# A change to a kernel

A Trainium2 kernel in Tile. Each change is traced through the code before it is run; then its result is given, and at the end why.

## The inputs

From the reference program:

~~~python
D_MODEL = 2048
BATCH = 1
SEQ = 512
DEPTH = 1
MEM_LEN = 256
HEAD_DIM = 64
A_WIDTH = 3 * D_MODEL // 8
A_HEADS = A_WIDTH // HEAD_DIM
A_PATTERNS = ((128, 1), (512, 4), (2048, 16))
B_WIDTH = D_MODEL // 4
B_HEADS = B_WIDTH // HEAD_DIM
BLOCK_Q = 128
C_HEADS = 4
C_VW = 3 * D_MODEL // 8
C_DV = C_VW // C_HEADS
C_DK = C_DV // 2
C_KW = C_HEADS * C_DK
C_GATE_RANK = 16
C_GATE_TAU = 16.0
C_CHUNK = 64
MIX_WIDTH = A_WIDTH + B_WIDTH + C_VW
PROJ_SPLITS = (A_WIDTH, A_WIDTH, A_WIDTH, B_WIDTH, B_WIDTH, B_WIDTH, B_HEADS, C_KW, C_KW, C_VW, C_VW, C_GATE_RANK)
PROJ_WIDTH = sum(PROJ_SPLITS)
CROSS_HEADS = 4
CROSS_DH = 128
CROSS_WIDTH = CROSS_HEADS * CROSS_DH
D_FF = ((8 * D_MODEL // 3 + 127) // 128) * 128
CONV_W = 3
REL_BUCKETS = 32
REL_MAX_DIST = 2048
EPS = 1e-6
kernel_name = 'hybrid_dilated_fox_gla_block'
_drawn_inputs = setup_inputs
def setup_inputs(seed: int = 0) -> dict:
    key = jax.random.key(seed)
    ks = jax.random.split(key, 21)
    def nrm(k, shape, scale):
        return jax.random.normal(k, shape, jnp.float32) * scale
    def gain(k, shape):
        return 1.0 + 0.05 * jax.random.normal(k, shape, jnp.float32)
    return {
        'x': nrm(ks[0], (BATCH, SEQ, D_MODEL), 1.0),
        'mem': nrm(ks[1], (BATCH, MEM_LEN, D_MODEL), 1.0),
        'rel_table': nrm(ks[2], (REL_BUCKETS, A_HEADS), 0.5),
        'mem_norm': gain(ks[3], (D_MODEL,)),
        'norm_final': gain(ks[4], (D_MODEL,)),
        'norm_mix': gain(ks[5], (DEPTH, D_MODEL)),
        'w_in': nrm(ks[6], (DEPTH, D_MODEL, PROJ_WIDTH), D_MODEL ** -0.5),
        'f_bias': 3.0 + nrm(ks[7], (DEPTH, B_HEADS), 0.1),
        'c_gate_w2': nrm(ks[8], (DEPTH, C_GATE_RANK, C_KW), C_GATE_RANK ** -0.5),
        'c_gate_b': nrm(ks[9], (DEPTH, C_KW), 0.1),
        'c_norm': gain(ks[10], (DEPTH, C_DV)),
        'w_out': nrm(ks[11], (DEPTH, MIX_WIDTH, D_MODEL), MIX_WIDTH ** -0.5),
        'norm_cross': gain(ks[12], (DEPTH, D_MODEL)),
        'w_cq': nrm(ks[13], (DEPTH, D_MODEL, CROSS_WIDTH), D_MODEL ** -0.5),
        'w_ckv': nrm(ks[14], (DEPTH, D_MODEL, 2 * CROSS_WIDTH), D_MODEL ** -0.5),
        'w_co': nrm(ks[15], (DEPTH, CROSS_WIDTH, D_MODEL), CROSS_WIDTH ** -0.5),
        'norm_ffn': gain(ks[16], (DEPTH, D_MODEL)),
        'w_up': nrm(ks[17], (DEPTH, D_MODEL, 2 * D_FF), D_MODEL ** -0.5),
        'conv_w': nrm(ks[18], (DEPTH, CONV_W, D_FF), CONV_W ** -0.5),
        'conv_b': nrm(ks[19], (DEPTH, D_FF), 0.02),
        'w_down': nrm(ks[20], (DEPTH, D_FF, D_MODEL), D_FF ** -0.5),
    }
def setup_inputs(seed=0):
    import zlib
    import numpy as np
    out = dict(_drawn_inputs(seed))
    spreads = {}
    factors = {'mem_norm': 7.73,
     'f_bias': 54.48,
     'c_gate_b': 3.45,
     'c_norm': 2.95,
     'norm_cross': 8.0,
     'conv_b': 36.901,
     'norm_ffn': 8.0}
    for name, (base, spread) in spreads.items():
        noise = np.random.default_rng([zlib.crc32(name.encode()), seed]).standard_normal(out[name].shape)
        drawn = base * np.exp(spread * noise) if base else spread * noise
        out[name] = __import__('jax').numpy.asarray(drawn.astype(out[name].dtype))
    for name, factor in factors.items():
        out[name] = (out[name] * factor).astype(out[name].dtype)
    return out
~~~

## The kernel

This version passes the check below. Parts that the changes do not touch are left out, as marked.

~~~python
import math
from collections import deque
from contextlib import ExitStack
import numpy as np
import concourse.bacc as bacc
import concourse.bass as bass
import concourse.tile as tile
from concourse import mybir
from concourse.bass_utils import run_bass_kernel_spmd
F32 = mybir.dt.float32
F32R = mybir.dt.float32r
I32 = mybir.dt.int32
AF = mybir.ActivationFunctionType
ALU = mybir.AluOpType
AX = mybir.AxisListType
P = 128
D = 2048
KT = D // P
S = 512
NT = S // P
MEM = 256
MT = MEM // P
EPS = 1e-6
DH = 64
A_HEADS = 12
B_HEADS = 8
A_PAIRS = A_HEADS // 2
B_PAIRS = B_HEADS // 2
C_HEADS = 4
# ... lines 30 to 35 stand in the diff
D_FF = 5504
FT = D_FF // P
HT = S // 2
NP = KT // 2
FK = 3
FP = (FT - FK) // 2
FC = ((0, 6), (6, 13), (13, 20))
GROUPS = 7
G_ORDER = (1, 2, 4, 5, 6, 3, 7)
ADDED = (5, 6, 4, 7)
SHIFT = 8
NV = KT // 4
UP_ORDER = (1, 5, 2, 6, 3, 4, 7)
LEVELS = (64, 32, 16, 8, 4, 2, 1)
A_PATTERNS = ((128, 1), (512, 4), (2048, 16))
REL_BUCKETS = 32
REL_MAX_DIST = 2048
NEG = -1e30
COL = (0, 512, 896, 1152)
PAR = 2
PTB = 4
WR = 5
WS = 5
QB = 1
W_G = 4
# ... lines 61 to 80 left out
G0 = 3 * P + B_HEADS + RANK
GX = 640
# ... lines 83 to 91 left out
def _units_pair(w, c0, c1):
    a = w.reshape(w.shape[0] // 256, 2, P, w.shape[1])
    parts = [a[:, i][:, :, c] for c, i in ((c0, 0), (c1, 0), (c1, 1), (c0, 1))]
    return np.stack([x.transpose(1, 0, 2).reshape(P, -1) for x in parts])
# ... lines 96 to 107 left out
def _t5_bucket(dist):
    max_exact = REL_BUCKETS // 2
    d = np.maximum(dist, 1).astype(np.float32)
    large = max_exact + (np.log(d / max_exact) / math.log(REL_MAX_DIST / max_exact)
                         * (REL_BUCKETS - max_exact)).astype(np.int32)
    return np.where(dist < max_exact, dist, np.minimum(large, REL_BUCKETS - 1)).astype(np.int32)
def _constants():
    f = np.float32
    d = 511 - np.arange(GX)
    count = np.zeros(GX, np.int64)
    for window, dil in A_PATTERNS:
        count += (d >= 0) & (d % dil == 0) & (d <= window)
    onehot = np.zeros((REL_BUCKETS, GX), f)
    ok = count > 0
    onehot[_t5_bucket(np.maximum(d, 0))[ok], np.arange(GX)[ok]] = 1.0
    lnm = np.full(GX, NEG, f)
    lnm[ok] = np.log(count[ok].astype(np.float64)).astype(f)
    lnm = np.repeat(lnm[None], A_HEADS, 0)
# ... lines 126 to 134 left out
    smask = np.ones((C_DK, S), f)
    smask[:, ::P] = 0.0
    return {
        "c_ident": np.eye(P, dtype=f), "c_onehot": onehot, "c_lnm": lnm, "c_tri": tri,
        "c_lmask": lmask, "c_smask": smask,
    }
def _pack(inp):
# ... lines 142 to 148 left out
    a["gains"] = np.concatenate([v.reshape(KT, P).T for v in vecs], axis=1)
# ... lines 150 to 153 left out
    a["w_qkc"] = _units_out(w_in, np.concatenate([heads_c(O_QC), heads_c(O_KC)]))
# ... lines 155 to 171 left out
    a["w_up"] = np.concatenate([_units_pair(w_up, slice(P * t, P * (t + 1)), slice(D_FF + P * t, D_FF + P * (t + 1)))
# ... lines 173 to 180 left out
    a["f_bias"] = f["f_bias"].reshape(B_HEADS, 1)
    a["rel_table"] = f["rel_table"]
    a["c_w2"] = f["c_gate_w2"][0]
    a["c_gb"] = f["c_gate_b"][0].reshape(C_HEADS, C_DK).T
    cn = f["c_norm"][0]
    a["c_nrm"] = np.concatenate([cn, cn, cn, cn]).reshape(6, P).T
    a.update(_constants())
    return {k: np.ascontiguousarray(v) for k, v in a.items()}
def _view(t, off, dims):
    return bass.AP(t.tensor, t.offset + off, [list(t.ap[0])] + [list(d) for d in dims])
class _Trunk:
    def __init__(self, tc, es, d, out):
        self.tc, self.es, self.nc, self.d, self.out = tc, es, tc.nc, d, out
        nc = tc.nc
        self.con = es.enter_context(tc.tile_pool(name="con", bufs=1))
        self.wp = es.enter_context(tc.tile_pool(name="wp", bufs=1))
        self.mc = es.enter_context(tc.tile_pool(name="mc", bufs=1))
        self.ps = es.enter_context(tc.tile_pool(name="ps", bufs=1, space=bass.MemoryType.PSUM))
        self.dr = es.enter_context(tc.tile_pool(name="dr", bufs=1, space=bass.MemoryType.DRAM))
        edge = es.enter_context(tc.tile_pool(name="edge", bufs=1, side="right"))
        edge.tile([P, 8], F32, name="edge")
        self.es_xp = ExitStack()
        self.xp = self.pool(self.es_xp, "xp", "right")
        self.bg = deque()
        self.credit = self.rate = 0
# ... lines 206 to 214 stand in the diff
        for _ in range(WARM):
            nc.tensor.matmul(warm[:, :P], self.ones, self.ones, start=True, stop=True)
        self.eps = con.tile([P, 1], F32, name="eps")
        nc.gpsimd.memset(self.eps, EPS)
        self.onesr = con.tile([P, P], F32R, name="onesr")
        nc.scalar.activation(self.onesr, self.ones, AF.Copy)
        self.mhalf = con.tile([P, 16], F32, name="mhalf")
        nc.gpsimd.memset(self.mhalf, -0.5)
        self.conv = con.tile([P, 4 * FT], F32, name="conv")
        self.tri = con.tile([P, P], F32, name="tri")
    def pool(self, es, name, side):
        return es.enter_context(self.tc.tile_pool(name=name, bufs=1, side=side, reuse_waits="tile"))
    def stream(self, k):
        pool = self.mc if k < 6 else self.mab
        return pool.tile([P, S], F32, name="str", tag="str", bufs=6 if k < 6 else 10)
    def advance(self, n):
        while n >= 1 and self.bg:
            for g in list(self.bg)[:PAR]:
                if n < 1:
# ... lines 234 to 246 left out
    def behind(self):
        return self.tc.issue_after(self.last.ins)
    def acc(self):
        return self.ps.tile([P, S], F32, name="acc", tag="acc", bufs=4)
    def pst(self, tag):
        return self.ps.tile([P, S], F32, name="ps" + tag, tag="att", bufs=4)
    def gain(self, i, k):
        return self.gains[:, i * KT + k:i * KT + k + 1]
# ... lines 255 to 258 left out
    def split(self, src, n=S):
        nc = self.nc
        hi, lo = self.xslot(n)
        nc.scalar.activation(hi, src, AF.Copy)
        nc.vector.tensor_tensor(lo, src, hi.bitcast(F32), op=ALU.subtract)
        return hi, lo
    def split_to(self, hi, lo, src, g):
        self.nc.scalar.activation(hi, src, AF.Copy, scale=g)
        self.nc.vector.scalar_tensor_tensor(lo, src, g, hi.bitcast(F32), op0=ALU.mult, op1=ALU.subtract)
        return hi, lo
    def split_weights(self, r):
        nc, n = self.nc, r.shape[-1]
        hi = self.wp.tile([P, n], F32R, name="whi", tag="whi", bufs=WS, padded_shape=[P, 512])
        lo = self.wp.tile([P, n], F32R, name="wlo", tag="wlo", bufs=WS, padded_shape=[P, 512])
        nc.scalar.activation(hi, r, AF.Copy)
        nc.vector.tensor_tensor(lo, r, hi.bitcast(F32), op=ALU.subtract)
        return hi, lo
    def split_gain(self, src, g, n=S):
        return self.split_to(*self.xslot(n), src, g)
    def weights(self, src, pieces=1, keep=False, between=None):
        nc = self.nc
        n = src.shape[-1]
        raw = self.wp.tile([P, n], F32, name="wraw", tag="wraw", bufs=WR, padded_shape=[P, 1024])
        for i in range(pieces):
            c = slice(i * n // pieces, (i + 1) * n // pieces)
            nc.sync.dma_start(out=raw[:, c], in_=src[:, c])
            if between and i == 0:
                between()
        parts = []
        for i in range(2):
            r = raw[:, i * n // 2:(i + 1) * n // 2]
# ... lines 290 to 292 left out
                hi = self.wp.tile([P, n // 2], F32R, name="whi", tag="whi", bufs=WS, padded_shape=[P, 512])
                lo = self.wp.tile([P, n // 2], F32R, name="wlo", tag="wlo", bufs=WS, padded_shape=[P, 512])
            nc.scalar.activation(hi, r, AF.Copy)
            nc.vector.tensor_tensor(lo, r, hi.bitcast(F32), op=ALU.subtract)
            parts.append((hi, lo))
        def get(off, w):
            h, o = divmod(off, n // 2)
            return parts[h][0][:, o:o + w], parts[h][1][:, o:o + w]
# ... lines 301 to 308 left out
    def out_units(self, src, nt, xs, evac, n=S):
        box = {}
        halves = len(xs) // 8
        def unit(half):
            if half == 0:
                box["ps"] = self.acc()
            w = self.weights(src[nt * halves + half])
            for kk in range(8):
                k = half * 8 + kk
                wh, wl = w(kk * P, P)
                self.mm3(box["ps"][:, :n], wh, wl, xs[k][0], xs[k][1], k == 0, k == len(xs) - 1)
                if kk == 3:
                    self.tick()
            if half == halves - 1:
                evac(box["ps"])
        return [lambda h=h: unit(h) for h in range(halves)]
    def nat_units(self, src, u0, xs, tiles, evac, pieces=False, bank=None):
        box = {}
        def unit(u):
            if u == 0:
                box["ps"] = [(bank or self.acc)() for _ in range(tiles)]
# ... lines 330 to 332 left out
            for t in range(tiles):
                for kk in range(2):
                    k = 2 * u + kk
                    wh, wl = w(kk * n, n)
                    tt = slice(t * P, (t + 1) * P)
                    xh, xl = xs(k)
# ... lines 339 to 341 left out
                    self.last = self.nc.tensor.matmul(o, xl[:, tt], wh, start=False, stop=(k == KT - 1))
# ... lines 343 to 347 left out
    def run(self, units, n=0):
        self.rate = n / 2
        for u in units:
            u()
            self.tick()
        self.rate = 0
    def stats(self, parts, n, name, pool=None):
        nc = self.nc
        tl = n // P
        ss = self.pst("T")
        for t in range(tl):
            for i, a in enumerate(parts):
                nc.tensor.matmul(ss[:, t:t + 1], a[:, t * P:(t + 1) * P], self.ones[:, 0:1],
                                 start=(i == 0), stop=(i == len(parts) - 1))
        rs = self.con.tile([P, tl], F32, name="rs" + name)
        nc.vector.tensor_scalar(rs, ss[:, :tl], 1.0 / D, EPS, op0=ALU.mult, op1=ALU.add)
        nc.gpsimd.tensor_tensor(rs, rs, self.mhalf[:, :tl], op=ALU.pow)
        def spread():
            bc = self.pst("T")
            for t in range(tl):
                dg = self.con.tile([P, P], F32, name="diag", tag="diag", bufs=2)
                nc.vector.tensor_scalar(dg, self.ident, rs[:, t:t + 1], None, op0=ALU.mult)
                nc.tensor.matmul(bc[:, t * P:(t + 1) * P], self.ones, dg, start=True, stop=True)
            big = (pool or self.con).tile([P, n], F32, name="R", tag="R", bufs=1)
            nc.scalar.activation(big, bc[:, :n], AF.Copy)
            return big
        return rs, spread
    def rms(self, parts, n, R, after=None, eps=EPS):
        ss = self.sums_of(parts, n)
        self.log_table(after or self.high)
        self.root(ss, n, R, *parts, eps=eps)
        return R
    def sums_of(self, parts, n):
        nc = self.nc
        ss = self.pst("T")[:, :n]
        for i, a in enumerate(parts):
            hi = self.wp.tile([P, n], F32R, name="shi", tag="whi", bufs=WS, padded_shape=[P, 512])
            lo = self.wp.tile([P, n], F32R, name="slo", tag="wlo", bufs=WS, padded_shape=[P, 512])
            self.high = nc.scalar.activation(hi, a, AF.Copy)
            nc.vector.tensor_tensor(lo, a, hi.bitcast(F32), op=ALU.subtract)
            with self.behind():
                nc.tensor.matmul(ss, self.onesr, hi, start=(i == 0), stop=False)
                nc.tensor.matmul(ss, self.onesr, lo, start=False, stop=(i == len(parts) - 1))
# ... lines 391 to 394 left out
    def root(self, ss, n, R, r, u, eps=EPS):
# ... lines 396 to 400 left out
        nc.vector.scalar_tensor_tensor(R, u, 1.5, r, op0=ALU.add, op1=ALU.mult)
    def pretile(self, shape, i):
        return self.pre.tile(shape, F32, name="ls%d" % i, tag="ls%d" % i, bufs=1, padded_shape=[shape[0], GX])
    def neg_log_sigmoid(self, z, shape):
        nc = self.nc
        p = shape[0]
        def t(i):
            return self.pretile(shape, i)
        mn, e, u, w = t(0), t(1), t(2), t(3)
        nc.vector.tensor_scalar(mn, z, 0.0, None, op0=ALU.min)
        nc.vector.scalar_tensor_tensor(e, mn, 2.0, z, op0=ALU.mult, op1=ALU.subtract)
        nc.scalar.activation(e, e, AF.Exp)
        nc.vector.tensor_scalar(u, e, 1.0, None, op0=ALU.add)
        nc.vector.scalar_tensor_tensor(w, u, 1.0, e, op0=ALU.subtract, op1=ALU.subtract)
        nc.scalar.activation(u, u, AF.Ln)
        nc.vector.tensor_tensor(w, w, mn, op=ALU.add)
        nc.vector.tensor_tensor(u, u, w, op=ALU.subtract)
        return u
    def attend(self, qf, kf, e, vv, bias_of, head, mix):
        nc, ab = self.nc, self.ab
        a = slice(DH * e, DH * e + DH)
        o = slice(DH - DH * e, 2 * DH - DH * e)
# ... lines 423 to 425 left out
        nc.scalar.activation(qs[a], qf[a], AF.Copy)
        nc.scalar.activation(kh[a], kf[a], AF.Copy)
        nc.scalar.activation(kh[o], kf[a], AF.Copy)
        nc.vector.tensor_tensor(qs[o], qf[a], qs[a].bitcast(F32), op=ALU.subtract)
        nc.vector.tensor_tensor(kl[a], kf[a], kh[a].bitcast(F32), op=ALU.subtract)
        nc.scalar.activation(kl[o], kl[a].bitcast(F32), AF.Copy)
        yield
        pth = ab.tile([P, 1280], F32R, name="pth", tag="pth", bufs=PB)
        ptl = ab.tile([P, 1280], F32R, name="ptl", tag="ptl", bufs=PB)
        nm = ab.tile([P, NT], F32, name="nm", tag="nm", bufs=3)
        sm = ab.tile([P, NT], F32, name="sm", tag="sm", bufs=3)
        pts = {}
        bias = bias_of(head)
        def scores(t):
            n = P * (t + 1)
            sc = self.pst("S")
            tt = slice(t * P, n)
            with self.behind():
# ... lines 444 to 450 left out
        def turn(t):
            n, pt = P * (t + 1), pts[t]
            tp = self.pst("T")
            with self.behind():
                for b in range(t + 1):
                    nc.tensor.transpose(tp[:, b * P:(b + 1) * P], pt[:, b * P:(b + 1) * P], self.ident)
            for b, step in ((0, 384), (2, 128)):
                m = min(t + 1 - b, 2)
                if m > 0:
# ... lines 460 to 462 left out
                    tv = tp[:, b * P:(b + m) * P].rearrange("p (b c) -> p b c", c=P)
                    nc.scalar.activation(hv, tv, AF.Copy)
                    nc.vector.tensor_tensor(lv, tv, hv.bitcast(F32), op=ALU.subtract)
        for f, t in ((scores, 0), (scores, 1), (turn, 0), (scores, 2), (turn, 1), (scores, 3), (turn, 2), (turn, 3)):
            f(t)
            yield
        po = self.pst("O")
        for b in range(NT):
            n = S - b * P
            st = vv[:, b, P * e:P * (e + 1)]
            with self.behind():
                nc.tensor.matmul(po[:, b * P:], st, pth[:, COL[b]:COL[b] + n], start=(b == 0), stop=False)
                nc.tensor.matmul(po[:, b * P:], st, ptl[:, COL[b]:COL[b] + n], start=False, stop=(b == NT - 1))
        tmp = ab.tile([P, S], F32, name="ot", tag="pt", bufs=PTB)
        nc.scalar.activation(tmp[a], po[o], AF.Copy)
        nc.vector.tensor_tensor(mix[a], po[a], tmp[a], op=ALU.add)
        yield
    def bias_a(self, h):
        nc = self.nc
        m = self.ab.tile([P, S], F32, name="ba", tag="ba", bufs=2)
        src = bass.AP(self.skew.tensor, self.skew.offset + h * P * GX + P - 1, [[GX - 1, P], [1, S]])
        nc.scalar.dma_start(out=m, in_=src)
        return lambda t: m[:, 384 - P * t:]
    def bias_b(self, h):
# ... lines 487 to 489 left out
        def get(t):
            b = self.ab.tile([P, P * (t + 1)], F32, name="bb", tag="pt", bufs=PTB, padded_shape=[P, S])
            ci = self.cnat[:, t, h:h + 1]
            if t:
                nc.vector.tensor_scalar(b[:, :P * t], cb[:, :P * t], ci, None, op0=ALU.subtract)
            nc.vector.scalar_tensor_tensor(b[:, P * t:], cb[:, P * t:P * (t + 1)], ci, self.tri,
                                           op0=ALU.subtract, op1=ALU.add)
            return b
        return get
    def qk_units(self, src, p, group, xs):
        box = {}
        def evac_q(ps):
            box["q"] = self.ab.tile([P, S], F32, name="qf", tag="qf", bufs=QB)
            self.nc.vector.scalar_tensor_tensor(box["q"], ps, DH ** -0.5, self.R, op0=ALU.mult, op1=ALU.mult)
        def evac_k(ps):
            box["k"] = self.ab.tile([P, S], F32, name="kf", tag="kf", bufs=QB)
            self.nc.vector.tensor_tensor(box["k"], ps, self.R, op=ALU.mult)
            mi = p if group == "a" else A_PAIRS + p
            self.mix[mi] = self.stream(6)
            for e in range(2):
                self.bg.append(self.attend(box["q"], box["k"], e, self.vv[group][p],
                                           self.bias_a if group == "a" else self.bias_b, 2 * p + e, self.mix[mi]))
        return self.out_units(src, 2 * p, xs, evac_q) + self.out_units(src, 2 * p + 1, xs, evac_k)
    def evac_v(self, t, ps, group, p0, pn):
        nc = self.nc
        for i in range(pn):
            if t == 0:
                self.vv[group][p0 + i] = self.vvp.tile([P, NT, 2 * P], F32R, name="vv", tag="vv", bufs=6)
            vv = self.vv[group][p0 + i]
            src = ps[:, i * P:(i + 1) * P].rearrange("p (e c) -> p e c", c=DH)
            base = vv[:, t, 0:1]
            hi = _view(base, 0, [[192, 2], [1, DH]])
            lo = _view(base, DH, [[DH, 2], [1, DH]])
            rs = self.rs[:, t:t + 1]
            nc.scalar.activation(hi, src, AF.Copy, scale=rs)
            nc.vector.scalar_tensor_tensor(lo, src, rs, hi.bitcast(F32), op0=ALU.mult, op1=ALU.subtract)
# ... lines 526 to 546 stand in the diff
            n = self.neg_log_sigmoid(zs, [C_DK, S])
            nc.vector.tensor_tensor_scan(self.gb[h], sm, n, 0.0, ALU.mult, ALU.add)
            yield
    def forget(self):
        nc, gl = self.nc, self.pre
        fb = self.con.tile([B_HEADS, 1], F32, name="fb")
        nc.scalar.dma_start(out=fb, in_=self.d["f_bias"])
        tp = self.pst("T")
        for t in range(NT):
            nc.tensor.transpose(tp[:B_HEADS, t * P:(t + 1) * P], self.fg[:, t, :B_HEADS], self.ident)
        z = gl.tile([B_HEADS, S], F32, name="fz", tag="zs", bufs=1)
        nc.vector.tensor_scalar(z, tp[:B_HEADS, :], fb, None, op0=ALU.add)
        n = self.neg_log_sigmoid(z, [B_HEADS, S])
        one = gl.tile([B_HEADS, S], F32, name="fone", tag="zs", bufs=1)
        nc.gpsimd.memset(one, 1.0)
        cn = gl.tile([B_HEADS, S], F32, name="cn")
        nc.vector.tensor_tensor_scan(cn, one, n, 0.0, ALU.mult, ALU.add)
        self.cdr = self.dr.tile([B_HEADS, S], F32, name="cdr")
# ... lines 565 to 588 stand in the diff
        self.skew = self.dr.tile([A_HEADS, P, GX], F32, name="skew")
        nc.scalar.dma_start(out=self.skew, in_=bass.AP(self.grev.tensor, self.grev.offset,
                                                       [[GX, A_HEADS], [0, P], [1, GX]]))
        yield
    def gla(self):
        nc, gl = self.nc, self.core
        lm = gl.tile([P, len(LEVELS) * 64 + P], I32, name="lmask")
        nc.scalar.dma_start(out=lm, in_=self.d["c_lmask"])
        nrm = gl.tile([P, 6], F32, name="cnrm")
        nc.scalar.dma_start(out=nrm, in_=self.d["c_nrm"])
        on = [self.gv[:, c, :] for c in range(NT)]
        ss = gl.tile([P, NT, C_HEADS], F32, name="oss")
        def w(name, shape=(C_DK, S), bufs=1):
            return gl.tile(list(shape), F32, name=name, tag=name, bufs=bufs)
        ke = gl.tile([C_DK, S], F32, name="ke")
        nc.gpsimd.memset(ke, 0.0)
        for h in range(C_HEADS):
            q, k, b = self.gq[h], self.gk[h], self.gb[h]
            at = w("at", (P, NT, P), 1)
            nc.gpsimd.memset(at, 0.0)
            for li, s in enumerate(LEVELS):
# ... lines 610 to 613 left out
                refb = ref.broadcast_to([C_DK, nb, s]) if s > 1 else ref
                e = w("e", (C_DK, 2, S // 2), 2)
                e0 = e[:, 0, :].rearrange("p (n s) -> p n s", s=s)
                e1 = e[:, 1, :].rearrange("p (n s) -> p n s", s=s)
                qe = w("qe", (C_DK, S // 2), 2)
                nc.vector.tensor_tensor(e0, refb, cut(b, 1), op=ALU.subtract)
                if s > 1:
                    nc.vector.tensor_tensor(e1, cut(b, 0), refb, op=ALU.subtract)
# ... lines 622 to 628 left out
                yield
                sc = self.pst("S")
                with self.behind():
                    for c in range(NT):
# ... lines 633 to 636 left out
                sv = sc[:, :256].rearrange("p (c n s) -> p c n s", c=NT, s=s)
                for c in range(NT):
                    nc.vector.copy_predicated(av[:, c], mv, sv[:, c])
                yield
            sc = self.pst("S")
            for c in range(NT):
                cc = slice(c * P, (c + 1) * P)
                nc.tensor.matmul(sc[:, cc], k[:, cc], q[:, cc], start=True, stop=True)
            mv = lm[:, len(LEVELS) * 64:].unsqueeze(1).broadcast_to([P, NT, P])
            nc.vector.copy_predicated(at, mv, sc.rearrange("p (c i) -> p c i", c=NT))
# ... lines 647 to 650 left out
            kx = w("kx", (C_DK, 3, P))
            b4 = b.rearrange("p (c i) -> p c i", c=NT)
            nc.vector.tensor_tensor(kx, b4[:, 0:3, :], b4[:, 0:3, P - 1:P].broadcast_to([C_DK, 3, P]),
                                    op=ALU.subtract)
            nc.scalar.activation(kx, kx, AF.Exp, scale=1.0 / TAU)
            nc.gpsimd.tensor_tensor(kx, kx, k.rearrange("p (c i) -> p c i", c=NT)[:, 0:3, :], op=ALU.mult)
            yield
            tp = self.pst("T")
            for c in range(3):
                nc.tensor.transpose(tp[:, c * C_DK:(c + 1) * C_DK], kx[:, c, :], self.ident[:C_DK, :C_DK])
            kn = w("kn", (P, 3 * C_DK))
            nc.scalar.activation(kn, tp[:, :3 * C_DK], AF.Copy)
            yield
            hv = slice(h * C_DV, (h + 1) * C_DV)
            st = None
            for c in range(NT):
                cc = slice(c * P, (c + 1) * P)
# ... lines 668 to 671 left out
                if c < NT - 1:
                    up = self.pst("T")
                    nc.tensor.matmul(up[:C_DK, :C_DV], kn[:, c * C_DK:(c + 1) * C_DK], self.gv[:, c, hv],
                                     start=True, stop=True)
                    sn = w("st", (C_DK, C_DV), 2)
                    if c == 0:
                        nc.vector.tensor_copy(sn, up[:C_DK, :C_DV])
                    else:
                        nc.vector.scalar_tensor_tensor(sn, st, eb[:, (c + 1) * P - 1:(c + 1) * P], up[:C_DK, :C_DV],
                                                       op0=ALU.mult, op1=ALU.add)
                    st = sn
                last = nc.scalar.activation(on[c][:, hv], o[:, :C_DV], AF.Copy)
                jk = w("jk", (P, C_DV))
                nc.scalar.activation(jk, o[:, :C_DV], AF.Square, accum_out=ss[:, c, h:h + 1])
                yield
# ... lines 687 to 689 left out
        for c in range(NT):
            for h in range(C_HEADS):
                hv = slice(h * C_DV, (h + 1) * C_DV)
                nc.vector.tensor_scalar(on[c][:, hv], on[c][:, hv], ss[:, c, h:h + 1], None, op0=ALU.mult)
            yield
# ... lines 695 to 698 left out
        for m in range(6):
            mx = self.mix[10 + m]
            tp = self.pst("T")
            for c in range(NT):
                nc.tensor.transpose(tp[:, c * P:(c + 1) * P], on[c][:, m * P:(m + 1) * P], self.ident)
            nc.vector.scalar_tensor_tensor(mx, tp, nrm[:, m:m + 1], mx, op0=ALU.mult, op1=ALU.mult)
            yield
    def mixer(self):
        nc, d, tc = self.nc, self.d, self.tc
        self.mix = {}
        self.vv = {"a": {}, "b": {}}
        es_vv, es_gl, es_ab = ExitStack(), ExitStack(), ExitStack()
        es_pre, es_core = ExitStack(), ExitStack()
        self.es_kv, self.es_mp = ExitStack(), ExitStack()
        self.vvp = self.pool(es_vv, "vvp", "right")
        gl = self.pool(es_gl, "gl", "right")
        self.pre = self.pool(es_pre, "pre", "right")
        self.fg = gl.tile([P, NT, B_HEADS + RANK], F32, name="fg")
        self.gq, self.gk, self.gb = [], [], []
        for h in range(C_HEADS):
            for g, n in ((self.gq, "gq"), (self.gk, "gk"), (self.gb, "gb")):
                g.append(gl.tile([C_DK, S], F32, name=n + str(h)))
        self.gv = gl.tile([P, NT, C_HEADS * C_DV], F32, name="gv")
        xs = {}
        parts = [self.pretile([P, S], i) for i in range(2)]
        def xtile(k):
            if k not in xs:
                raw = self.raw_tile(d["xT"], k, S, k == 0)
# ... lines 727 to 734 stand in the diff
            nc.scalar.activation(self.fg[:, t, :], ps[:, 384:G0], AF.Copy, scale=self.rs[:, t:t + 1])
        self.run(self.nat_units(d["w_first"], 0, xtile, NT, evac_first, True))
        nc.scalar.dma_start(out=self.tri, in_=d["c_tri"])
        nc.scalar.dma_start(out=self.conv, in_=d["conv"])
        xl = [xs[k] for k in range(KT)]
        def evac_c(dst, scale, j):
            def f(ps):
                for rows, o, h in ((96, 0, j), (32, 96, 3)):
                    src = ps[o:o + rows]
                    dv = dst[h] if h < 3 else dst[3][32 * j:32 * j + 32]
                    r = self.R[o:o + rows]
                    if scale is None:
                        nc.vector.tensor_tensor(dv, src, r, op=ALU.mult)
                    else:
                        nc.vector.scalar_tensor_tensor(dv, src, scale, r, op0=ALU.mult, op1=ALU.mult)
            return f
# ... lines 751 to 759 stand in the diff
                                     scale=self.rs[:, t:t + 1])
            self.run(self.nat_units(d["w_vc"], 8 * i, lambda k: xl[k], NT, evac_vc), W_V)
        self.flush()
        es_pre.close()
        self.core = self.pool(es_core, "core", "right")
        self.bg.append(self.gla())
        for m in range(6):
            def evac_r(ps, m=m):
                self.mix[10 + m] = self.stream(0)
                nc.vector.tensor_tensor(self.mix[10 + m], ps, self.R, op=ALU.mult)
            self.run(self.out_units(d["w_rc"], m, xl, evac_r), W_R)
        self.run(self.nat_units(d["w_va"], 0, lambda k: xl[k], NT, lambda t, ps: self.evac_v(t, ps, "a", 3, 3)), W_VA)
        self.flush()
        es_core.close()
        es_gl.close()
        self.mab = self.pool(self.es, "mab", "left")
        self.ab = self.pool(es_ab, "ab", "right")
        for p in range(A_PAIRS):
            self.run(self.qk_units(d["w_qka"], p, "a", xl), W_A)
        self.run(self.nat_units(d["w_vb"], 0, lambda k: xl[k], NT, lambda t, ps: self.evac_v(t, ps, "b", 0, 4)), W_VB)
        for p in range(B_PAIRS):
            self.run(self.qk_units(d["w_qkb"], p, "b", xl), W_B)
# ... lines 782 to 798 left out
        units = [self.out_units(d["w_o"], n, Lazy(), evac_o(n)) for n in range(KT)]
        self.rate = W_O / 2
        for n in range(4):
            units[n][0]()
# ... lines 803 to 809 left out
        for n in range(4):
            units[n][1]()
        mem = self.memory()
        for n in range(4, KT):
            for u in units[n]:
# ... lines 815 to 819 left out
    def memory(self):
        nc, mp = self.nc, self.mp
        parts = [mp.tile([P, MEM], F32, name="msq%d" % i) for i in range(2)]
        self.mem = []
        for k in range(KT):
# ... lines 825 to 827 left out
            raw = four[:, k % 4, :]
            hi = mp.tile([P, MEM], F32R, name="mhi%d" % k)
            lo = mp.tile([P, MEM], F32R, name="mlo%d" % k)
            self.mem.append(self.split_to(hi, lo, raw, self.gain(4, k)))
            self.square(k, raw, parts, lambda n: mp.tile([P, n], F32, name="msqt", tag="msqt", bufs=2))
            if k % 4 == 3:
                yield
        self.mrs, spread = self.stats(parts, MEM, "m", mp)
        yield
        self.mR = spread()
        yield
    def resid(self, dt, ps, prev, sqs, tmp=None):
        nc = self.nc
        x1 = self.stream(dt) if prev is None else prev
        if prev is None:
            nc.vector.tensor_tensor(x1, ps, self.raw_tile(self.d["xT"], dt, S), op=ALU.add)
            self.x1[dt] = x1
        else:
            nc.vector.tensor_tensor(x1, ps, x1, op=ALU.add)
        if sqs is not None:
            self.square(dt, x1, sqs, tmp)
    def raw_tile(self, src, k, n, split=False):
        per = 1024 // n
# ... lines 851 to 858 stand in the diff
    def square(self, dt, x, sqs, tmp):
        nc = self.nc
        if dt < 2:
            nc.gpsimd.tensor_tensor(sqs[dt], x, x, op=ALU.mult)
        else:
            n = x.shape[-1]
            sq = tmp(n)
            nc.scalar.activation(sq, x, AF.Square)
            eng = nc.vector if dt % 2 else nc.gpsimd
            added = eng.tensor_tensor(sqs[dt % 2], sqs[dt % 2], sq, op=ALU.add)
            if eng is nc.gpsimd:
                self.pooled = added
    def cross(self):
        nc, d, tc = self.nc, self.d, self.tc
        es = ExitStack()
        kv, mp = self.kv, self.mp
        kh, kl = {}, {}
        def evac_k(h):
            def f(ps):
# ... lines 878 to 881 left out
                nc.scalar.activation(kh[h], kf, AF.Copy)
                nc.vector.tensor_tensor(kl[h], kf, kh[h].bitcast(F32), op=ALU.subtract)
# ... lines 884 to 888 left out
        first = [u for h in range(X_HEADS) for u in self.out_units(d["w_ck"], h, self.mem, evac_k(h), MEM)]
# ... lines 890 to 894 left out
        for i, u in enumerate(first):
            more((i >= H0) + (i >= H1))
            u()
            if i == ST:
                R = self.rms(self.sqs, S, self.con.tile([P, S], F32, name="R", tag="R"))
# ... lines 900 to 905 left out
        def head(h, qf, t0, tn):
# ... lines 907 to 909 left out
            nc.scalar.activation(qh, qf, AF.Copy)
            nc.vector.tensor_tensor(ql, qf, qh.bitcast(F32), op=ALU.subtract)
            pth = cx.tile([P, MT, n], F32R, name="cpth", tag="cpth", bufs=2, padded_shape=[P, MT, S])
            ptl = cx.tile([P, MT, n], F32R, name="cptl", tag="cptl", bufs=2, padded_shape=[P, MT, S])
            nm = cx.tile([P, NT], F32, name="cnm", tag="cnm", bufs=2)
            sm = cx.tile([P, NT], F32, name="csm", tag="csm", bufs=2)
            yield
            pts = {}
            def scores(t):
                sc = self.pst("S")
                with self.behind():
# ... lines 921 to 927 left out
            def turn(t):
                tp = self.pst("T")
                with self.behind():
                    for b in range(MT):
                        nc.tensor.transpose(tp[:, b * P:(b + 1) * P], pts[t][:, b * P:(b + 1) * P], self.ident)
                tt = slice(t * P, (t + 1) * P)
                tv = tp[:, :MEM].rearrange("p (b c) -> p b c", c=P)
                nc.scalar.activation(pth[:, :, tt], tv, AF.Copy)
                nc.vector.tensor_tensor(ptl[:, :, tt], tv, pth[:, :, tt].bitcast(F32), op=ALU.subtract)
            for t in range(tn):
                scores(t)
                yield
                if t >= XL:
                    turn(t - XL)
                    yield
            for t in range(max(tn - XL, 0), tn):
                turn(t)
                yield
            po = self.pst("O")
            hc = slice(h * X_DH, (h + 1) * X_DH)
            with self.behind():
# ... lines 949 to 951 left out
            tk = slice(t0 * P, (t0 + tn) * P)
            if t0 == 0:
                oT[h] = (ox.tile([P, S], F32R, name="coh%d" % h), ox.tile([P, S], F32R, name="col%d" % h))
            nc.scalar.activation(oT[h][0][:, tk], po[:, :n], AF.Copy)
            nc.vector.tensor_tensor(oT[h][1][:, tk], po[:, :n], oT[h][0][:, tk].bitcast(F32), op=ALU.subtract)
            yield
        def evac_q(h, t0, tn):
            tk = slice(t0 * P, (t0 + tn) * P)
            def f(ps):
                qf = cx.tile([P, tn * P], F32, name="cqf", tag="cqf", bufs=2, padded_shape=[P, S])
                nc.vector.scalar_tensor_tensor(qf, ps[:, :tn * P], X_DH ** -0.5, R[:, tk], op0=ALU.mult, op1=ALU.mult)
# ... lines 963 to 965 left out
        for h in range(X_HEADS - 1):
            self.run(self.out_units(d["w_cq"], h, hs, evac_q(h, 0, NT)), W_X)
# ... lines 968 to 970 left out
        for t0 in (0, NT // 2):
            tk = slice(t0 * P, (t0 + NT // 2) * P)
# ... lines 973 to 978 left out
            evac_q(h, t0, NT // 2)(ps)
# ... lines 980 to 988 left out
        slots = [(j, v) for j in UP_ORDER for v in range(NV)]
# ... lines 990 to 1039 left out
        nc.scalar.activation(s1, pa, AF.Copy)
        w2 = self.halves(raws[0])
        part(2)
        self.product(2, w2, pe, True, True)
# ... lines 1044 to 1046 left out
        nc.scalar.activation(s5, pc, AF.Copy)
# ... lines 1048 to 1069 left out
    def down_sums(self):
        d = self.d
        self.two, self.last_sums = {}, []
        for c, (p0, p1) in enumerate(FC):
            mid = (p0 + p1) // 2
            for k0, k1 in ((p0, mid), (mid, p1)):
                t = self.dr.tile([(k1 - k0) * P, 1024], F32, name="two%d" % k0)
# ... lines 1077 to 1079 left out
                for k in range(k0, k1):
                    self.two[k] = t[(k - k0) * P:(k - k0 + 1) * P]
# ... lines 1082 to 1087 left out
        src = {1: w[0], 2: w[3], 3: w[2]}
# ... lines 1089 to 1097 left out
    def token_sums(self, v, tmp, place):
        nc = self.nc
        y = []
        for e in range(2):
            t = tmp.tile([P, 2, S], F32, name="y%d" % e, tag="y%d" % e, bufs=2 - e)
            for i in range(2):
                k = 4 * v + 2 * i + e
                nc.scalar.activation(t[:, i, :], self.x1[k], AF.Copy, scale=self.gain(2, k))
# ... lines 1106 to 1109 left out
        src = {1: a11, 2: a12, 4: a22, 5: sa, 6: sb, 3: sb, 7: sa}
        made = {5: (a22, a21, ALU.subtract), 6: (sa, a11, ALU.add), 3: (sb, a12, ALU.subtract),
                7: (a21, a11, ALU.subtract)}
        def part(j):
# ... lines 1114 to 1116 left out
            nc.scalar.activation(th, src[j], AF.Copy)
            nc.vector.tensor_tensor(tl, src[j], th.bitcast(F32), op=ALU.subtract)
# ... lines 1119 to 1123 left out
            t = self.wp.tile([P, 1024], F32, name="wraw", tag="wraw", bufs=WR)
# ... lines 1125 to 1128 left out
    def product(self, j, parts, ps, start, stop):
        for i in range(NP):
            th, tl = parts[i // 4]
            c = slice(i % 4 * P, (i % 4 + 1) * P)
            sh, sl = self.sums[j, i // 2]
            m = slice(i % 2 * HT, (i % 2 + 1) * HT)
            self.mm3(ps, th[:, c], tl[:, c], sh[:, m], sl[:, m], start and i == 0, stop and i == NP - 1, more=True)
    def up(self):
# ... lines 1137 to 1143 left out
        lo, hi = slice(0, HT), slice(HT, S)
        self.R = self.con.tile([P, S], F32, name="R", tag="R")
# ... lines 1146 to 1151 left out
        def one(f):
# ... lines 1153 to 1157 left out
            else:
# ... lines 1159 to 1166 left out
                nc.scalar.activation(s1, pa, AF.Copy)
                tt(b11, b11, b12, ALU.add)
                if f == 1:
                    self.root(self.ss, S, self.R, *self.sqs)
                    for v, t in zip(self.inv, (lo, hi)):
                        nc.vector.scalar_tensor_tensor(v, self.ss[:, t], D * EPS, self.R[:, t],
# ... lines 1173 to 1175 left out
                nc.scalar.activation(s5, pc, AF.Copy)
                self.product(2, self.halves(b21), pa, False, True)
                nc.scalar.activation(val[:, lo], pa, AF.Copy)
                tt(b11, b11, b22, ALU.add)
                self.product(6, self.halves(b11), pb, True, True)
            tt(u2, s1, pb, ALU.subtract)
# ... lines 1182 to 1201 left out
            tt(u3, s1, pb, ALU.subtract)
# ... lines 1203 to 1212 left out
        def gate(f, gp, val):
            nc.vector.scalar_tensor_tensor(gp[:, 2:], gp[:, 2:], -1.0, self.R, op0=ALU.mult, op1=ALU.mult)
# ... lines 1215 to 1227 left out
            else:
# ... lines 1229 to 1231 left out
                tt(q0[:, lo], c[:, hi], a[:, hi], ALU.subtract)
                tt(q0[:, hi], q0[:, lo], a[:, lo], ALU.add)
                tt(q1[:, lo], q0[:, hi], c[:, lo], ALU.subtract)
                tt(q1[:, hi], a[:, hi], a[:, lo], ALU.subtract)
# ... lines 1236 to 1242 left out
        return self.wp.tile([P, 1024], F32, name="wraw", tag="wraw", bufs=WR)
    def gated(self, k, tiles):
        parts = []
        for t in tiles:
            c, n = len(parts), min(t.shape[-1] // HT, GROUPS - len(parts))
            self.nc.gpsimd.dma_start(out=t[:, :n * HT], in_=self.gd[2 * k][:, c * HT:(c + n) * HT])
            parts += [t[:, i * HT:(i + 1) * HT] for i in range(n)]
        return parts
    def ffn(self):
# ... lines 1252 to 1254 left out
        lo, hi = slice(0, HT), slice(HT, S)
# ... lines 1256 to 1259 left out
        def raw_tile(src, n, pool=None):
# ... lines 1261 to 1263 left out
                t = self.wp.tile([P, n], F32, name="wraw", tag="wraw", bufs=WR, padded_shape=[P, 1024])
            nc.sync.dma_start(out=t, in_=src)
            return t
        def columns(raw, cuts):
            blocks, c0 = [], 0
            for c in cuts:
                th, tl = self.split_weights(raw[:, c0:c0 + c])
# ... lines 1271 to 1274 left out
        rows = [cells[GROUPS * r:GROUPS * (r + 1)] for r in range(GROUPS)]
        def cell(c, k, j):
            i = UP_ORDER.index(j)
            t = rows[i][k] if c % 2 else rows[k][i]
            return t[:, lo], t[:, hi]
        def load(c, k, parts):
            for j, src in zip(G_ORDER, parts):
                h, l = cell(c, k, j)
                nc.scalar.activation(h, src, AF.Copy)
                nc.vector.tensor_tensor(l, src, h.bitcast(F32), op=ALU.subtract)
        for k, parts in enumerate(self.early):
            load(0, k, parts)
# ... lines 1287 to 1291 left out
        rows[-1].append(fp.tile([P, S + SHIFT], F32R, name="cell")[:, SHIFT:])
# ... lines 1293 to 1296 left out
        def chunk(c):
# ... lines 1298 to 1304 left out
            for k in range(n):
# ... lines 1306 to 1308 left out
                sums = columns(raw_tile(self.two[p0 + k], 1024), (512, 512))
# ... lines 1310 to 1319 left out
            nc.scalar.activation(t1, ps[1], AF.Copy)
            nc.scalar.activation(t5, ps[5], AF.Copy)
            todo.extend([
                lambda: tt(w, ps[2], t1, ALU.add),
                lambda: into(0, lo, w, ALU.add),
                lambda: tt(u, t1, ps[6], ALU.subtract),
                lambda: tt(w, ps[3], u, ALU.add),
                lambda: tt(w, w, t5, ALU.add),
                lambda: into(1, lo, w, ALU.subtract),
                lambda: tt(u, u, ps[7], ALU.subtract),
# ... lines 1330 to 1332 left out
                lambda: into(1, hi, u, ALU.subtract)])
            cuts = (384, 384) if n == 6 else (512, 384)
            def product(raw, j, out, start, stop, end=False):
                blocks = columns(raw, cuts)
# ... lines 1337 to 1343 left out
            for to, raw, src in later if c == len(FC) - 1 else ():
                nc.gpsimd.dma_start(out=raw, in_=src)
                tail_of(to, raw)
            for q in range(6):
# ... lines 1348 to 1363 left out
                nc.scalar.activation(s1, pa, AF.Copy)
                product(made(0, b11, b12), 5, pc, True, True, end)
                nc.scalar.activation(s5, pc, AF.Copy)
                product(raw_tile(src[1], n * P) if pre else b21, 2, pa, False, True, end)
                nc.scalar.activation(val[:, lo], pa, AF.Copy)
                product(made(1, b11, b22), 6, pb, True, True, end)
                tt(u2, s1, pb, ALU.subtract)
# ... lines 1371 to 1380 left out
                tt(u3, s1, pb, ALU.subtract)
                tt(val[:, hi], u3, pd, ALU.add)
                tt(gp[:, hi], u3, s5, ALU.add)
                for i, (t, op) in enumerate(((val, ALU.add), (gp, ALU.subtract))):
                    x = self.x1[4 + 2 * q + i]
                    tt(x, x, t, op)
        free = iter([rows[r][i] for i in range(GROUPS) for r in range(GROUPS)])
        gk, ws = [], []
        def tail_part(to, raw):
            t = next(free)
            nc.scalar.activation(t[:, lo], raw, AF.Copy)
            tt(t[:, hi], raw, t[:, lo].bitcast(F32), ALU.subtract)
            to.append((t[:, lo], t[:, hi]))
        def tail_of(to, raw):
            to.append([])
            for i in range(raw.shape[-1] // HT):
                tail.append(lambda i=i, r=to[-1]: tail_part(r, raw[:, i * HT:(i + 1) * HT]))
        for c in range(len(FC)):
            if c == len(FC) - 1:
                (q0, q1, g), (a0, a1), (b0, b1) = stage[:3]
                later = [(gk, t[:, :S], self.gd[2 * FP + i]) for i, t in enumerate((q0, q1, g))]
# ... lines 1402 to 1414 left out
        def finish(hf, dt):
            tok = toks[hf]
            ps = self.pst("D")[:, :tw]
            c = slice(dt % 2 * P, (dt % 2 + 1) * P)
            for k in range(FK):
                (wh, wl), (gh, gl) = ws[dt // 2][k], gk[k][hf]
                self.mm3(ps, wh[:, c], wl[:, c], gh, gl, k == 0, k == FK - 1)
# ... lines 1422 to 1431 left out
            if on_pool(hf, dt):
                nc.scalar.activation(x, x, AF.Copy, scale=self.gain(3, dt))
# ... lines 1434 to 1436 left out
        def write(hf):
            tok = toks[hf]
            R, (r, u), Rs = spreads[hf], sqs[hf][:2], copies[hf]
            for dt in range(KT):
# ... lines 1441 to 1445 left out
                else:
                    nc.vector.scalar_tensor_tensor(x, x, self.gain(3, dt), R, op0=ALU.mult, op1=ALU.mult)
                eng = nc.gpsimd if hf and on_pool(hf, dt) else nc.sync if dt % 2 else nc.scalar
                eng.dma_start(out=self.out[dt * P:(dt + 1) * P, tok], in_=x)
                if dt % 2:
                    yield
# ... lines 1452 to 1499 left out
~~~

## The check

Each version is built for the chip and then run in the instruction-level simulator with its race detector on. The run must end, and the outputs must be finite and agree with the reference within bounds. A version can fail by a data race, a semaphore race, a deadlock, NaN or inf, wrong values, a read of memory that it has not written, or a refusal by the build. The simulator fills memory that was never written with NaN and refuses most reads of bytes that still belong to an earlier tile. Tile gives a tile its slot at its first write; tiles of one tag take their slots in the order in which the code first writes them, while other ready work may be reordered; a deadlock over slots is found when the kernel is built. The race detector takes semaphore waits and drains, with what follows from them, as order. Queue order serves between TensorE's matmuls and transposes, except in the row-tile case below; on another engine it does not order a compute instruction's write after an earlier compute instruction's read, whatever the distance. It also counts as data races, when nothing orders them, two engines on one PSUM bank and 32-partition quadrant, reads included; two matmuls from different row tiles of one tiling mode into one bank and quadrant; and two Pool instructions in which different Q7 cores both read or both write the same 16 partitions, the cores being counted from each operand's start partition. A wait on an engine's compute instruction covers its earlier compute instructions. Most reads of SBUF or PSUM bytes last written under another tensor's name are refused, padding included.

## Change 1, to the kernel above

~~~diff
--- before.py
+++ after.py
@@ -30,6 +30,7 @@
 C_DK = 96
 C_DV = 192
 RANK = 16
+THREE = 80
 TAU = 16.0
 X_HEADS = 4
 X_DH = 128
@@ -206,9 +207,7 @@
         nc.scalar.preload_act_table_set("natural_log_exp_and_others")
         con = self.con
         self.gains = con.tile([P, 5 * KT], F32, name="gains")
-        nc.scalar.dma_start(out=self.gains, in_=d["gains"])
         self.ident = con.tile([P, P], F32, name="ident")
-        nc.scalar.dma_start(out=self.ident, in_=d["c_ident"])
         self.ones = con.tile([P, P], F32, name="ones")
         nc.gpsimd.memset(self.ones, 1.0)
         warm = self.pst("W")
@@ -526,21 +525,35 @@
     def gates(self):
         nc, gl = self.nc, self.pre
         d = self.d
-        w2 = gl.tile([RANK, C_HEADS * C_DK], F32, name="w2")
-        nc.scalar.dma_start(out=w2, in_=d["c_w2"])
+        rows = [slice(o, o + RANK) for o in (0, 32, 64)]
+        w2 = gl.tile([THREE, C_HEADS * C_DK], F32, name="w2")
+        nc.gpsimd.memset(w2, 0.0)
+        for r in rows:
+            nc.scalar.dma_start(out=w2[r], in_=d["c_w2"])
+        fg3 = gl.tile([P, NT, THREE], F32, name="fg3")
+        nc.gpsimd.memset(fg3, 0.0)
         gb = gl.tile([C_DK, C_HEADS], F32, name="gb")
         nc.scalar.dma_start(out=gb, in_=d["c_gb"])
         sm = gl.tile([C_DK, S], F32, name="smask")
         nc.scalar.dma_start(out=sm, in_=d["c_smask"])
+        for r in rows:
+            nc.gpsimd.tensor_copy(fg3[:, :, r], self.fg[:, :, B_HEADS:])
+        yield
+        w3 = gl.tile([THREE, C_HEADS * C_DK], F32R, name="w3")
+        nc.scalar.activation(w3, w2, AF.Copy)
+        nc.vector.tensor_tensor(w3[rows[2]], w2[rows[2]], w3[rows[2]].bitcast(F32), op=ALU.subtract)
         tp = self.pst("T")
-        for t in range(NT):
-            nc.tensor.transpose(tp[:RANK, t * P:(t + 1) * P], self.fg[:, t, B_HEADS:], self.ident)
-        glT = gl.tile([RANK, S], F32, name="glT")
-        nc.vector.tensor_copy(glT, tp[:RANK, :])
+        with self.behind():
+            for t in range(NT):
+                nc.tensor.transpose(tp[:THREE, t * P:(t + 1) * P], fg3[:, t, :], self.ident)
+        g3 = gl.tile([THREE, S], F32R, name="g3")
+        nc.scalar.activation(g3, tp[:THREE], AF.Copy)
+        nc.vector.tensor_tensor(g3[rows[1]], tp[rows[1]], g3[rows[1]].bitcast(F32), op=ALU.subtract)
         yield
         for h in range(C_HEADS):
             z = self.pst("O")
-            nc.tensor.matmul(z[:C_DK, :], w2[:, h * C_DK:(h + 1) * C_DK], glT, start=True, stop=True)
+            with self.behind():
+                nc.tensor.matmul(z[:C_DK, :], w3[:, h * C_DK:(h + 1) * C_DK], g3, start=True, stop=True)
             zs = gl.tile([C_DK, S], F32, name="zs", tag="zs", bufs=1)
             nc.vector.tensor_scalar(zs, z[:C_DK, :], gb[:, h:h + 1], None, op0=ALU.add)
             yield
@@ -565,24 +578,34 @@
         nc.scalar.dma_start(out=self.cdr, in_=cn)
         yield
         tq = self.pst("T")
-        for t in range(NT):
-            nc.tensor.transpose(tq[:, t * B_HEADS:(t + 1) * B_HEADS], cn[:, t * P:(t + 1) * P],
-                                self.ident[:B_HEADS, :B_HEADS])
+        with self.behind():
+            for t in range(NT):
+                nc.tensor.transpose(tq[:, t * B_HEADS:(t + 1) * B_HEADS], cn[:, t * P:(t + 1) * P],
+                                    self.ident[:B_HEADS, :B_HEADS])
         self.cnat = self.con.tile([P, NT, B_HEADS], F32, name="cnat")
         nc.vector.tensor_copy(self.cnat, tq[:, :NT * B_HEADS].rearrange("p (t h) -> p t h", h=B_HEADS))
         yield
     def rel_bias(self):
         nc, gl = self.nc, self.pre
-        oh = self.pretile([REL_BUCKETS, GX], 0)
-        nc.scalar.dma_start(out=oh, in_=self.d["c_onehot"])
-        ln = self.pretile([A_HEADS, GX], 1)
+        two = [slice(0, REL_BUCKETS), slice(REL_BUCKETS, 2 * REL_BUCKETS)]
+        oh = self.pretile([2 * REL_BUCKETS, GX], 0)
+        tb = gl.tile([2 * REL_BUCKETS, A_HEADS], F32, name="tb")
+        for r in two:
+            nc.scalar.dma_start(out=oh[r], in_=self.d["c_onehot"])
+            nc.scalar.dma_start(out=tb[r], in_=self.d["rel_table"])
+        ohr = gl.tile([2 * REL_BUCKETS, GX], F32R, name="ohr")
+        nc.scalar.activation(ohr, oh, AF.Copy)
+        tbr = gl.tile([2 * REL_BUCKETS, A_HEADS], F32R, name="tbr")
+        nc.scalar.activation(tbr, tb, AF.Copy)
+        nc.vector.tensor_tensor(tbr[two[1]], tb[two[1]], tbr[two[1]].bitcast(F32), op=ALU.subtract)
+        ln = gl.tile([A_HEADS, GX], F32, name="ln")
         nc.scalar.dma_start(out=ln, in_=self.d["c_lnm"])
-        tb = gl.tile([REL_BUCKETS, A_HEADS], F32, name="tb")
-        nc.scalar.dma_start(out=tb, in_=self.d["rel_table"])
+        yield
         gr = self.pretile([A_HEADS, GX], 2)
         for c, n in ((0, 512), (512, 128)):
             g = self.pst("O")
-            nc.tensor.matmul(g[:A_HEADS, :n], tb, oh[:, c:c + n], start=True, stop=True)
+            with self.behind():
+                nc.tensor.matmul(g[:A_HEADS, :n], tbr, ohr[:, c:c + n], start=True, stop=True)
             nc.vector.tensor_tensor(gr[:, c:c + n], g[:A_HEADS, :n], ln[:, c:c + n], op=ALU.add)
         self.grev = self.dr.tile([A_HEADS, GX], F32, name="grev")
         nc.scalar.dma_start(out=self.grev, in_=gr)
@@ -727,8 +750,7 @@
                 xs[k] = self.split_gain(raw, self.gain(0, k))
                 self.square(k, raw, parts, lambda n: self.pretile([P, n], 2 + k % 2))
                 if k == KT - 1:
-                    self.rs, spread = self.stats(parts, S, "x")
-                    self.R = spread()
+                    self.rs, self.spread = self.stats(parts, S, "x")
             return xs[k]
         def evac_first(t, ps):
             self.evac_v(t, ps, "a", 0, 3)
@@ -751,9 +773,15 @@
         self.bg.append(self.gates())
         self.bg.append(self.forget())
         self.bg.append(self.rel_bias())
+        def spread():
+            with self.behind():
+                self.R = self.spread()
         for j in range(6):
-            self.run(self.out_units(d["w_qkc"], j, xl,
-                                    evac_c(self.gq if j < 3 else self.gk, C_DK ** -0.5 if j < 3 else None, j % 3)), W_G)
+            units = self.out_units(d["w_qkc"], j, xl,
+                                   evac_c(self.gq if j < 3 else self.gk, C_DK ** -0.5 if j < 3 else None, j % 3))
+            if j == 0:
+                units.insert(1, spread)
+            self.run(units, W_G)
         for i in range(2):
             def evac_vc(t, ps, i=i):
                 nc.scalar.activation(self.gv[:, t, 384 * i:384 * (i + 1)], ps[:, :384], AF.Copy,
@@ -851,8 +879,10 @@
         if k % per == 0:
             self.raw = self.wp.tile([P, per, n], F32, name="xraw", tag="wraw", bufs=WR, padded_shape=[P, 1024 // n, n])
             if split:
-                for i in range(per):
-                    self.nc.sync.dma_start(out=self.raw[:, i, :], in_=src[k // per, :, i, :])
+                self.nc.scalar.dma_start(out=self.raw[:, 0, :], in_=src[0, :, 0, :])
+                self.nc.scalar.dma_start(out=self.gains, in_=self.d["gains"])
+                self.nc.sync.dma_start(out=self.raw[:, 1, :], in_=src[0, :, 1, :])
+                self.nc.scalar.dma_start(out=self.ident, in_=self.d["c_ident"])
             else:
                 self.nc.sync.dma_start(out=self.raw, in_=src[k // per])
         return self.raw[:, k % per, :]
~~~

### Trace

1. Hunks in order.
   - `THREE = 80` is a new constant.
   - The `gains` and `ident` loads leave `__init__`.
   - `gates` gets three 16-row copies of `w2` in 80 partitions, `fg3`, `w3`, `g3`, one more `yield`, and PE work under `behind()`.
   - `forget` puts its last transposes under `behind()`.
   - `rel_bias` gets 64-row `oh`, `tb`, `ohr` and `tbr`, moves `ln` out of tag `ls1`, and gains a `yield`.
   - `xtile` keeps `self.spread` uncalled, and a unit at `j == 0` calls it.
   - `raw_tile` with `split` issues the x halves on two queues, with `gains` and `ident` among them.

2. Are `gains` and `ident` written before their first read?
   - `xtile(0)` calls `self.raw_tile(d["xT"], k, S, k == 0)`, so `split` is true only at k=0. Both DMAs are traced there, and `split_gain(raw, self.gain(0, k))` follows.
   - The printed warm-up matmuls use `self.ones`. The first printed reads of `ident` are in `forget`, `gates` and `spread`, after all sixteen x tiles.
   - With n=512, `per` is 2. The two DMAs fill `raw[:, 0, :]` and `raw[:, 1, :]` from `src[0]`, as the loop did for k=0. Tile orders each reader behind its DMA.

3. Is `self.R` set before an evacuation reads it?
   - `evac_first` uses `self.rs`, which `stats` sets when `xtile(15)` runs, before the last unit evacuates.
   - `xl` has 16 entries, so `out_units` gives two units. `units.insert(1, spread)` makes [half 0, spread, half 1], and `evac` runs only in half 1. For j=1 to 5 and for `evac_r`, R already exists.
   - The ticks around spread may run `gates`, `forget` or `rel_bias`; none names `self.R`.
   - `spread` takes one `pst("T")` of four, writes it in four matmuls and copies it out at once. `diag` has two slots, and each is freed by its own matmul. It holds no `pst` or `diag` slot across a unit, and the next tile of tag `R` in `con` comes only in `cross`, so no slot cycle arises.

4. The gate operands, by rows. `rows` is 0:16, 32:48, 64:80.
   - `nc.gpsimd.memset(w2, 0.0)` writes all 80 partitions, and the three DMAs then overwrite the rows, so 16:32 and 48:64 stay zero.
   - `fg3` is zeroed in full, and three Pool copies fill columns 0:16, 32:48 and 64:80 from `self.fg[:, :, B_HEADS:]`. `evac_first` wrote those 16 columns for all four t.
   - All Pool operands start at partition 0, so a given Q7 core serves the same partitions in each, and Tile supplies the waits.
   - The transposes give `tp[:80]` in 4 × 128 = 512 columns, one bank, fully written.
   - `w3` holds rounded w everywhere, except rows 64:80, which hold w minus rounded w. `g3` holds rounded g, except rows 32:48, which hold the remainder.
   - The contraction gives wh·gh + wh·gl + wl·gh; the zero rows add nothing. Only wl·gl is dropped.

5. Is any of those operands illegal, or a PSUM conflict?
   - `w3[rows[2]]` has both SBUF inputs and the output starting at 64. The Trainium skill's Vector engine page says that two SBUF inputs starting in different quadrants can hang; here they share quadrant 2.
   - For `g3[rows[1]]`, one input is PSUM at 32 and the other SBUF at 32, so only one tensor comes from PSUM.
   - ACT reads `tp[:THREE]`, and DVE then reads `tp[rows[1]]` in the same bank. DVE also reads `g3`, which that activation wrote, so the two reads are ordered.
   - Both matmul operands are F32R written by ACT or DVE as F32R. The output is 96 × 512, one bank, a single group with `start=True`.

6. `rel_bias`.
   - `oh[r]` and `tb[r]` for 0:32 and 32:64 fill all 64 rows before the activations read them. The one-hot is exact when rounded. `tbr[32:64]` is the remainder, with inputs and output starting at 32.
   - The sum is hi + lo of the table entry. `ln`, holding -1e30, stays F32 and is added by DVE.
   - Output widths are 512 and 128, each in its own `pst("O")`; every matmul there has K=64 from partition 0, so no two row tiles mix.

7. Do the new yields leave a single-slot tag held across another generator?
   - `PAR` is 2, so `gates` and `forget` alternate. `forget` uses `zs` (fz, then fone) and ls0 to ls3 inside one segment. `gates` now makes its first `zs` in its third segment, and the following segment consumes it.
   - `forget`'s other segment, `tq`, uses no `zs`. When `rel_bias` joins, its first segment writes ls0 as `oh` and ends with `ohr` having read it.
   - `ln` would have held ls1 across the yield, but it now has its own tile. `gr`, in ls2, is written and sent out in one segment. `neg_log_sigmoid` and its scan also stay in one segment. No ring of slots forms.

8. Does `behind()` create a cycle? It adds an edge from PE work to `self.last`, which is already traced. In `nat_units`, `self.last` is visibly set before the bg work starts. The edges always point backwards.

9. Space, in bytes per partition while `pre` is open.
   - x pairs 65,536; `wp` 20,480 + 10,240 + 10,240; `mc` 12,288; `vvp` 24,576; `gl` 24,576 + 12,288 + 384; `con` with `edge`, from its printed tiles alone, about 6,450. That is about 187,060.
   - `pre` was about 20,060: ls 10,240, zs 2,048, w2 1,536, glT 2,048, smask 2,048, cn 2,048, small ones.
   - It is now about 28,060, having lost glT (2,048) and gained fg3 1,280, w3 1,536, g3 2,048, ohr 2,560, ln 2,560 and tbr.
   - The total of these items is about 215,120. The Trainium skill's SBUF page gives 224 KiB active, or about 208 KiB (212,992) after the descriptor scratch. The sum fits 229,376 and lies about 2 KiB over the latter.

10. Which limit holds here? The scratch this build reserves, and `xslot`, are in lines left out.
    - x, `wp`, `mc`, `vvp`, `con` as counted above and `mab` (20,480) make about 170,290. With `pt` 8,192, `ba` 4,096, `qf` and `kf` 4,096, one slot each of `qs`, `kh`, `kl` at 6,144, and `pth` and `ptl` at 10,240 per PB, PB=2 gives about 213,500 in code that builds.
    - PB is left out, and PB=1 would stay under 208 KiB. Two heads run abreast, which makes PB=2 the likelier value and a smaller scratch plausible. The question stays open.

11. Weighing. Values, order, slots and operand rules all close on printed lines. The remaining risk is a build refusal for space in `pre`, which would come first if the default scratch applies. The riskiest new access is the in-bank DVE read `tp[rows[1]]` after ACT's read, closed by its operand `g3[rows[1]].bitcast(F32)`. The forecast is a pass, with no space as the alternative.

Verdict before the run: it passes the check (chance of passing: 71 in 100).

### Result

The version passed the check.

## Why change 1 passed

A near version deadlocked:

~~~text
DeadlockException: Deadlock detected!
Tile ls1_752 (needed by I-756, InstTensorScalarPtr from kernel.py::410) is waiting for a slot of tag 'ls1' (without tag= or offset=, a tile's tag is its name) of pool 'pre' (bufs=1); all of that tag's slots are held by ls1_735.
Tile zs_800 (needed by I-801, InstTensorScalarPtr from kernel.py::558) is waiting for a slot of tag 'zs' (without tag= or offset=, a tile's tag is its name) of pool 'pre' (bufs=1); all of that tag's slots are held by zs_722.
[cut]
~~~

From that version to this one:

~~~diff
--- before.py
+++ after.py
@@ -599,5 +599,5 @@
         nc.scalar.activation(tbr, tb, AF.Copy)
         nc.vector.tensor_tensor(tbr[two[1]], tb[two[1]], tbr[two[1]].bitcast(F32), op=ALU.subtract)
-        ln = self.pretile([A_HEADS, GX], 1)
+        ln = gl.tile([A_HEADS, GX], F32, name="ln")
         nc.scalar.dma_start(out=ln, in_=self.d["c_lnm"])
         yield
~~~

The weakest place is `rel_bias`, which now has a `yield` between the load of `ln` and the add that reads it. The `ls` tags have one slot each in `pre`, and `gates` uses them in `neg_log_sigmoid`.

The near version kept `ln=self.pretile([A_HEADS, GX], 1)`, so `ln` held `ls1` over that yield. The message fits: `ls1_752`, needed by I-756, is likely `e`, the first write of `t(1)`, and `ls1_735` is likely `ln`.

`ln` is released only by the add that writes `gr`, a tile of `ls2`. A tag's tiles are first written in code order, so if `gates` was traced in the gap, its `u` in `ls2` precedes `gr`. `u` is computed from `e`, and `e` waits for `ln`'s slot. That closes a ring. The `zs_800` wait is likely a later head of `gates` behind `zs_722`, whose reader is stuck in the same ring.

The rule about slots comes from the check's text and the message. `gl.tile([A_HEADS, GX], F32, name="ln")` gives `ln` its own slot. `oh` still sits in `ls0`, but its reader, the `ohr` activation, stands before the yield; `gr` is written and sent out after it, in one segment. The older kernel kept `ln` in `ls1` safely because no yield stood between its load and its add.

On a chip. No chip run of this version is shown, and a pass in the simulator leaves that open.

The trace in hindsight. Step 7 decided it: "`ln` would have held ls1 across the yield, but it now has its own tile" is what the near version's message bears out, though the step does not follow the ring through `gr` and `ls2`. Step 11 names `tp[rows[1]]` as the riskiest access, while the fragile place lay in the slots.

The items listed in steps 9 and 10 add up to about 215,120 and 213,500 bytes. Both rest on left-out lines, `xslot` and PB among them, as step 10 partly says. The pass settles the open doubt: the build found space. It does not show which scratch size the build reserves. The interleaving in step 7 also leans on the left-out part of `advance`.

To carry over. When a `yield` is added to a generator that shares single-slot tags with another, list every tile written before the yield and read after it, and check that none holds a tag the other generator needs before that reader can run.
